# A change to a kernel

A Trainium2 kernel in raw Bass. Each change is traced through the code before it is run; then its result is given, and at the end why.

## The inputs

From the reference program:

~~~python
D_MODEL = 1024
BATCH = 1
SEQ = 512
DEPTH = 2
GRID_W = 64
CTX_LEN = 256
N_MOD = 9
D_FF = 2816
RMS_EPS = 1e-6
A_HEADS = 8
A_KV_HEADS = 2
A_HEAD_DIM = 64
WINDOW = 128
BLOCK = WINDOW
ROPE_BASE = 10000.0
B_HEADS = 4
B_DK = 64
B_DV = 128
B_GATE_RANK = 16
B_GATE_NORM = 16.0
B_CHUNK = 64
POOL_WINDOWS = (2, 4, 8, 16)
POOL_GROUP = D_MODEL // len(POOL_WINDOWS)
A_Q = A_HEADS * A_HEAD_DIM
A_KV = A_KV_HEADS * A_HEAD_DIM
B_QK = B_HEADS * B_DK
B_V = B_HEADS * B_DV
PROJ_SIZES = (A_Q, A_KV, A_KV, B_QK, B_QK, B_V, B_V, 2 * B_GATE_RANK)
PROJ_DIM = A_Q + 2 * A_KV + 2 * B_QK + 2 * B_V + 2 * B_GATE_RANK
MIX_OUT = A_Q + B_V
DEPTH_2 = 1
M_HEADS = 4
M_V_DIM = 128
M_QK_DIM = 64
M_CHUNK = 64
WINDOWS = (128, 512, 2048)
DILATIONS = (1, 4, 16)
ROT_DIM = A_HEAD_DIM // 4
ROPE_THETA = 500000.0
MIX_WIDTH = M_HEADS * M_V_DIM + A_HEADS * A_HEAD_DIM
IN_COLS = sum(IN_SPLITS)
HALF_STEP = 0.5
EPS = 1e-6
NEG_INF = -1e30
_drawn_inputs = setup_inputs
def setup_inputs(seed=0):
    out = dict(first_inputs(seed))
    for name, value in second_inputs(seed + 1).items():
        if name != "x":
            out[name + "_2"] = value
    return out
def setup_inputs(seed=0):
    import zlib
    import numpy as np
    out = dict(_drawn_inputs(seed))
    spreads = {}
    factors = {'b_mod': 3.782,
     'w_a2_f': 4.567,
     'b_a_f': 8.0,
     'w_a2_b': 3.524,
     'b_a_b': 8.0,
     'sink': 8.0,
     'gla_g': 7.691,
     'b_ada_2': 2.859,
     'g_ffn1_2': 8.0,
     'g_mix_2': 8.0,
     'g_q_2': 8.0,
     'g_k_2': 8.0,
     'g_mh_2': 64.0,
     'g_ffn2_2': 23.354,
     'g_final_2': 8.437}
    for name, (base, spread) in spreads.items():
        noise = np.random.default_rng([zlib.crc32(name.encode()), seed]).standard_normal(out[name].shape)
        drawn = base * np.exp(spread * noise) if base else spread * noise
        out[name] = jnp.asarray(drawn.astype(out[name].dtype))
    for name, factor in factors.items():
        out[name] = (out[name] * factor).astype(out[name].dtype)
    return out
~~~

## The kernel

This version passes the check below. Parts that the changes do not touch are left out, as marked.

~~~python
from collections import namedtuple
from contextlib import ExitStack
import numpy as np
import concourse.bass as bass
from concourse import mybir
F32 = mybir.dt.float32
F32R = mybir.dt.float32r
BF16 = mybir.dt.bfloat16
I32 = mybir.dt.int32
ALU = mybir.AluOpType
ACT = mybir.ActivationFunctionType
AXX = mybir.AxisListType.X
D = 1024
T = 512
# ... lines 15 to 19 left out
NUNIT = 5
# ... lines 21 to 32 left out
AQ, AK, AV, GQ, GK, GV, GR, GZ = 0, 4, 5, 6, 8, 10, 14, 18
MQ, MK, MV, MO, MG, DQ, DK, DV = 0, 2, 4, 8, 12, 13, 17, 21
NIN2 = 25
Tok = namedtuple("Tok", "sem value")
NONE = Tok(None, 0)
class Sig:
    def __init__(self, sem):
        self.sem, self.n = sem, 0
    def next(self, by=1):
        self.n += by
        return Tok(self.sem, self.n)
class Eng:
    def __init__(self, e):
        self.e, self.passed = e, {}
    def wait_ge(self, sem, value):
        if value > self.passed.get(id(sem), 0):
            self.e.wait_ge(sem, value)
            self.passed[id(sem)] = value
class Step:
    def tensor(self, pe):
        pass
    def scalar(self, act):
        pass
    def vector(self, dve):
        pass
# ... lines 58 to 67 left out
        self.landed = P.raw[self.slot].next(16)
        self.before, P.inslot[self.slot] = P.inslot[self.slot], self
        self.users = []
class Lent:
    def __init__(self, users):
        self.users = users
class LoadStep(Step):
    def __init__(self, ld):
        self.ld = ld
# ... lines 77 to 83 left out
    def __init__(self, P, name, view, src, by_act):
        self.view, self.src, self.by_act = view, src, by_act
        self.landed = P.s[name].next(16)
# ... lines 87 to 89 left out
    def scalar(self, act):
        if self.by_act:
            act.e.dma_start(self.view, self.src).then_inc(self.landed.sem, 16)
class Unit:
    def __init__(self, P, ld, ring):
        at = ring.places[ring.n % len(ring.places)]
        ring.n += 1
        self.ld = ld
        self.hi, self.lo = ring.WH[:, at, :], ring.WL[:, at, :]
        self.before, ring.at[at] = ring.at.get(at), self
        self.hi_done, self.lo_done = P.s["w_hi"].next(), P.s["w_lo"].next()
        ld.users = [self.hi_done, self.lo_done]
        self.used = NONE
class Ring:
    def __init__(self, WH, WL, places):
        self.WH, self.WL, self.places, self.n, self.at = WH, WL, list(places), 0, {}
    def shrink(self, n):
        size = len(self.places)
        order = [self.places[(self.n - 2 + i) % size] for i in range(size)]
# ... lines 109 to 111 left out
    def __init__(self, P, src, ring, loaded=None):
        self.load = None if loaded else LoadStep(Load(P, src))
        self.u = Unit(P, loaded or self.load.ld, ring)
# ... lines 115 to 123 left out
    def vector(self, dve):
        u = self.u
        dve.wait_ge(*u.hi_done)
        dve.e.tensor_tensor(u.lo, u.ld.view, u.hi.bitcast(F32), ALU.subtract).then_inc(u.lo_done.sem, 1)
def dense(pe, out, u, ws, x, wide, first, last, done=NONE):
# ... lines 129 to 140 left out
        self.P = P
        for _ in range(3):
            self.landed = P.s["const"].next(16)
        P.consts = self.landed
        self.silu = [P.s["cond"].next() for _ in range(3)]
        P.cond = self.silu[-1]
    def sync(self, sp):
        P = self.P
# ... lines 149 to 151 left out
    def tensor(self, pe):
        pe.wait_ge(*self.landed)
    def vector(self, dve):
        dve.wait_ge(*self.landed)
    def gpsimd(self, pool):
        pool.wait_ge(*self.landed)
    def scalar(self, act):
        act.wait_ge(*self.landed)
        for i, n in enumerate(("c", "c_ctx", "c_2")):
            act.e.activation(self.P.SC[:, :, i], self.P.vec(n, 0, 8), ACT.Silu).then_inc(self.silu[i].sem, 1)
class Diag(Step):
    def __init__(self, P, cond, dst):
        self.P, self.cond, self.dst = P, cond, dst
        self.done = P.s["sp_diag"].next()
    def vector(self, dve):
        P = self.P
# ... lines 168 to 172 left out
    def __init__(self, P, diag, half, bank, after=()):
        self.P, self.diag, self.bank, self.after = P, diag, bank, after
        self.dst = diag.dst[:, half * 512:(half + 1) * 512]
        self.summed, self.done = P.s["sp_mm"].next(), P.s["sp_out"].next()
    def tensor(self, pe):
        P = self.P
# ... lines 179 to 181 left out
        pe.e.matmul(P.banks[self.bank], P.ONE, self.dst, start=True, stop=True).then_inc(self.summed.sem, 1)
    def scalar(self, act):
        act.wait_ge(*self.summed)
        act.e.activation(self.dst, self.P.banks[self.bank], ACT.Copy).then_inc(self.done.sem, 1)
class ModRow:
    def __init__(self, P, blk, row):
        self.P, self.blk, self.row = P, blk, row
# ... lines 189 to 192 left out
    def __init__(self, r, f):
        r.ld[f] = Load(r.P, r.src[f])
        super().__init__(r.ld[f])
class ModDot(Step):
    def __init__(self, P, row, f, view, landed, conds):
        self.P, self.row, self.f, self.view, self.landed, self.conds = P, row, f, view, landed, conds
        self.free = P.dotfree[row % 2]
        self.before = P.dotted
        self.spread = [P.spread, P.spread_x]
        self.dump = P.DUMP[:, :]
        self.done = [P.s["mod_dot"].next() for _ in conds]
        P.dotted = self.done[-1]
# ... lines 205 to 215 left out
    def __init__(self, P, k, view, landed, nf):
        self.P, self.k, self.view, self.landed, self.nf = P, k, view, landed, nf
        self.done = P.s["mod_mm"].next()
    def tensor(self, pe):
        P, k = self.P, self.k
# ... lines 221 to 226 left out
class ModDone(Step):
    def __init__(self, P, blk, row, nc, done, nf=0, mul=NONE):
        self.P, self.blk, self.row, self.done, self.nf, self.mul = P, blk, row, done, nf, mul
        self.third, self.jj = row // 3, row % 3
        self.i = 3 * blk + self.third
        self.sums, self.ders = [], []
        for _ in range(nc):
# ... lines 234 to 238 left out
        P.modt[self.i, self.jj] = self.ders[-1] or self.sums[-1]
    def vector(self, dve):
        P, jj, third, blk, row = self.P, self.jj, self.third, self.blk, self.row
        bias = P.vec("b_mod" if blk < 2 else "b_ada_2", (blk if blk < 2 else 0) * 72 + 8 * row, 8)
# ... lines 243 to 245 left out
        for j in range(len(self.sums)):
            nf = self.nf
            M, R = P.MOD[:, self.i, j, 8 * jj:8 * jj + 8], P.DER[:, self.i, :, 8 * j:8 * j + 8]
# ... lines 249 to 262 left out
    def __init__(self, P):
        self.P, self.before = P, P.rooted
        P.rooted = self.done = P.s["root"].next()
    def scalar(self, act):
        P = self.P
        act.wait_ge(*self.before)
        act.e.activation(P.ROOT[:, 0:1], P.EPSC[0:6, :], ACT.Sqrt).then_inc(self.done.sem, 1)
class Sums:
    def __init__(self, P, w):
        self.P, self.w = P, w
        self.sq, self.add, self.free, self.ready = {}, {}, {}, {}
    def plan(self, k, ready):
        P = self.P
        self.free[k] = P.safree if k == 0 else P.sqfree[k % 2]
# ... lines 277 to 283 left out
    def square(self, act, k):
        P, w = self.P, self.w
        act.wait_ge(*self.ready[k])
        act.wait_ge(*self.free[k])
        dst = P.SA[:, 0:w] if k == 0 else P.SQ[:, k % 2, 0:w]
        act.e.activation(dst, P.XT[:, k, 0:w], ACT.Square).then_inc(self.sq[k].sem, 1)
        if k == 7:
            self.root.scalar(act)
    def late(self, dve, k):
# ... lines 293 to 297 left out
class SumX(Step):
    def __init__(self, P, k, landed):
        self.P, self.k, self.landed = P, k, landed
        self.free = P.xadd[k - 2] if k > 2 else (P.xadd[0] if k else NONE)
        self.sq = P.s["sum_sq"].next()
        self.last = P.xadd[k - 1] if k else NONE
        P.xadd[k] = P.s["x_add"].next() if k else self.sq
        P.sat = P.xadd[k]
        if k:
            P.sqfree[k % 2] = P.xadd[k]
    def scalar(self, act):
        P, k = self.P, self.k
# ... lines 310 to 312 left out
        act.e.activation(P.SQ[:, k % 2, :] if k else P.SA[:, :], P.XT[:, k, :], ACT.Square).then_inc(self.sq.sem, 1)
    def gpsimd(self, pool):
        P, k = self.P, self.k
        if k:
            pool.wait_ge(*self.sq)
            pool.wait_ge(*self.last)
            pool.e.tensor_tensor(P.SA[:, :], P.SA[:, :], P.SQ[:, k % 2, :], ALU.add).then_inc(P.xadd[k].sem, 1)
class Newton:
    def __init__(self, P, ss_ready):
        self.ready = ss_ready
        self.v, self.root = P.s["rs_dve"].next(), P.s["rs_act"].next()
        self.inv, self.half, self.prod, self.done = (P.s["rs_dve"].next() for _ in range(4))
    def scalar(self, act, R, V):
        act.wait_ge(*self.v)
        act.e.activation(R, V, ACT.Sqrt).then_inc(self.root.sem, 1)
    def vector(self, dve, R, V, ss, width):
# ... lines 329 to 335 left out
        dve.e.tensor_tensor(V, V, R, ALU.mult).then_inc(self.prod.sem, 1)
        dve.wait_ge(*self.prod)
        dve.e.scalar_tensor_tensor(R, V, 1.5, R, ALU.add, ALU.mult).then_inc(self.done.sem, 1)
class RstdSum(Step):
    def __init__(self, P, nq):
        self.P, self.nq = P, nq
# ... lines 342 to 344 left out
        P.factor = self.newton.done
    def tensor(self, pe):
        P = self.P
        out = P.banks[7][0:6, 256:384]
        pe.wait_ge(*self.sat)
        for q in range(self.nq):
            m = pe.e.matmul(out, P.Z11[:, 5 - q:11 - q], P.SA[:, q * 128:(q + 1) * 128], start=q == 0, stop=True,
                            skip_group_check=q > 0)
        m.then_inc(self.summed.sem, 1)
    def scalar(self, act):
        self.newton.scalar(act, self.P.R6[:, 0:128], self.P.R6[:, 128:256])
    def vector(self, dve):
        P = self.P
        self.newton.vector(dve, P.R6[:, 0:128], P.R6[:, 128:256], P.banks[7][0:6, 256:384], 1024)
class RstdSpread(Step):
    def __init__(self, P, nq):
        self.P, self.nq, self.ready, self.free = P, nq, P.factor, P.downfree
        P.rstd = self.done = P.s["rs_row"].next()
    def tensor(self, pe):
        P = self.P
# ... lines 365 to 367 left out
            m = pe.e.matmul(P.banks[4 + q // 4][:, (q % 4) * 128:(q % 4) * 128 + 128], P.SEL6[:, q, :],
                            P.R6[:, 0:128], start=True, stop=True)
        m.then_inc(self.done.sem, 1)
class H:
    def __init__(self, HH, HL, HC):
        self.HH, self.HL, self.HC = HH, HL, HC
        self.hi, self.lo = {}, {}
    def x(self, k, c0):
        return (self.HH[:, k, :], self.HL[:, k, :]) if c0 == 0 else self.HC[:, k, :]
    def wait(self, pe, k, c0):
# ... lines 378 to 387 stand in the diff
            c0 = segs[at[0]][0]
            h.hi[at[1], c0], h.lo[at[1], c0] = P.s["n_hi"].next(), P.s["n_lo"].next()
            self.free[at] = P.sqfree[at[1] % 2]
            P.sqfree[at[1] % 2] = h.lo[at[1], c0]
        P.downfree = self.scaled[self.order[-1]]
    def parts(self, n, k):
        c0, c1, j = self.segs[n]
        h = self.h
        hh, hl = (h.HH[:, k, :], h.HL[:, k, :]) if c0 == 0 else (h.HC[:, k, 0:TC], h.HC[:, k, TC:2 * TC])
        return c0, c1, j, self.P.SQ[:, k % 2, 0:c1 - c0], hh, hl
    def scalar(self, act):
        for t in self.after:
            act.wait_ge(*t)
        for n, k in self.order:
            c0, c1, j, t_, hh, hl = self.parts(n, k)
            act.wait_ge(*self.scaled[n, k])
            act.e.activation(hh, t_, ACT.Identity, bias=self.P.mod_b(self.mi, k, j)).then_inc(self.h.hi[k, c0].sem, 1)
    def vector(self, dve):
        P, h = self.P, self.h
        def low(n, k):
            c0, c1, j, t_, hh, hl = self.parts(n, k)
            dve.wait_ge(*h.hi[k, c0])
            dve.e.scalar_tensor_tensor(hl, t_, P.mod_b(self.mi, k, j), hh.bitcast(F32),
                                       ALU.add, ALU.subtract).then_inc(h.lo[k, c0].sem, 1)
        for t in self.after:
            dve.wait_ge(*t)
        dve.wait_ge(*self.rstd)
        dve.wait_ge(*P.modt[self.mi, 0])
        dve.wait_ge(*P.modt[self.mi, 1])
        for i, (n, k) in enumerate(self.order):
            c0, c1, j, t_, hh, hl = self.parts(n, k)
# ... lines 419 to 424 left out
class FinalNorm(Step):
    def __init__(self, P, gname, sums):
        self.P, self.gname, self.sums, self.rstd = P, gname, sums, P.rstd
        self.done = []
# ... lines 429 to 434 left out
        P.downfree = self.done[-1]
    def scalar(self, act):
        if self.sums:
            for k in range(8):
                self.sums.square(act, k)
    def vector(self, dve):
        P = self.P
        dve.wait_ge(*self.rstd)
# ... lines 443 to 448 left out
    def sync(self, sp):
        if not self.sums:
            for k in range(8):
                sp.wait_ge(*self.done[k])
                sp.e.dma_start(self.P.a["out"][:, k, :], self.P.XT[:, k, 0:T]).then_inc(self.P.stored.sem, 16)
# ... lines 454 to 456 left out
        self.P, self.mi, self.segs, self.h = P, mi, segs, h
# ... lines 458 to 460 left out
        sb = lambda n, s, dt: P.sb(ctx, P.name(n), s, dt)
        self.GH, self.GL = sb("GH", [128, self.NG, T], F32R), sb("GL", [128, self.NG, T], F32R)
        self.GC = sb("GC", [128, self.NG, 2 * TC], F32R) if two else None
        self.S = sb("S", [128, 2, self.w], F32)
# ... lines 465 to 473 left out
class Up(Step):
    def __init__(self, F, c, units):
        P = self.P = F.P
        self.F, self.c, self.units = F, c, units
        ns = len(F.segs)
        self.bank, self.free, self.done = {}, {}, {}
# ... lines 480 to 484 left out
        order = [(q, n) for n in range(ns) for q in range(2)] if c == 0 else [(q, n) for q in range(2) for n in range(ns)]
        for at in order:
# ... lines 487 to 489 left out
        self.copy, self.add, self.silu, self.mul, self.hi, self.lo, self.sfree, self.sxfree = ({} for _ in range(8))
# ... lines 491 to 512 left out
    def tensor(self, pe):
        F, P = self.F, self.P
# ... lines 515 to 534 left out
    def tiles(self, n):
        F, c = self.F, self.c
        c0, c1, j = F.segs[n]
# ... lines 538 to 542 left out
        F, P, c = self.F, self.P, self.c
# ... lines 544 to 562 left out
    def vector(self, dve):
        F, P = self.F, self.P
# ... lines 565 to 581 left out
class Down(Step):
    def __init__(self, F, fs, units, sums=None):
        P = self.P = F.P
        self.F, self.fs, self.units, self.sums = F, fs, units, sums
        self.bank, self.free, self.done, self.evac = {}, {}, {}, {}
# ... lines 587 to 601 left out
        P.downfree = F.dfree[b]
    def tensor(self, pe):
        F, P, fs = self.F, self.P, self.fs
# ... lines 605 to 615 left out
    def scalar(self, act):
        if self.sums:
            for d in range(8):
                self.sums.square(act, d)
    def vector(self, dve):
        F, P = self.F, self.P
# ... lines 622 to 633 left out
class Proj:
    def __init__(self, P, h, banks, side):
        self.P, self.h, self.banks, self.side = P, h, banks, side
        self.free = {b: NONE for b in banks}
# ... lines 638 to 640 left out
    def bank(self):
# ... lines 642 to 649 left out
        self.ch, self.u, self.c0, self.c1 = ch, unit, c0, c1
        self.b = pr.bank()
        self.free = pr.free[self.b]
        self.out = pr.P.banks[self.b]
        self.done = None
# ... lines 655 to 658 left out
        self.order = [(p, k) for p in parts for k in range(8)] if one else [
            (p, k) for at in (0, T) for k in range(8) for p in parts if p.c0 == at]
# ... lines 661 to 672 left out
class Evac(Step):
    def __init__(self, pr, p, dst, f, after=(), scale=1.0, bias=None, rows=None, XS=None):
        P = pr.P
        self.P, self.p, self.dst, self.f, self.after, self.scale, self.bias, self.rows = P, p, dst, f, after, scale, bias, rows
        self.ctx = p.c0 > 0
# ... lines 678 to 684 left out
        self.done = P.s["p_out"].next(self.n)
# ... lines 686 to 689 left out
    def scalar(self, act):
# ... lines 691 to 700 left out
        if self.n > 1:
            for g, dst in enumerate(self.dst):
                act.e.activation(dst, src[64 * g:64 * g + 36, :], self.f, bias=self.bias[g]).then_inc(self.done.sem, 1)
# ... lines 704 to 706 left out
    def vector(self, dve):
        if self.ctx:
            p = self.p
            dve.wait_ge(*p.done)
            dve.wait_ge(*self.copied)
# ... lines 712 to 714 left out
        P = self.P = pr.P
        self.x, self.ready, self.PR, self.RT, self.TMP, self.tables = x, ready, PR, RT, TMP, tables
        self.b, self.free = pr.sidebank()
        self.turned = P.s["side_mm"].next()
        self.sin, self.cos = P.s["rope"].next(), P.s["rope"].next()
        self.before = P.ropedone
        P.ropedone = self.done = P.s["rope"].next()
# ... lines 722 to 726 left out
        pe.e.matmul(self.P.banks[self.b], self.PR, self.x, start=True, stop=True).then_inc(self.turned.sem, 1)
# ... lines 728 to 736 left out
class Turn(Step):
    def __init__(self, pr, src, n, dst, ready, slot):
        P = self.P = pr.P
        self.src, self.n, self.dst, self.ready = src, n, dst, ready
        self.b, self.free = pr.sidebank()
        self.turned = P.vbfree[slot] = P.s["side_mm"].next()
        self.done = pr.sidefree[self.b] = P.s["turn"].next()
# ... lines 744 to 750 left out
    def vector(self, dve):
        dve.wait_ge(*self.turned)
        dve.e.tensor_copy(self.dst, self.P.banks[self.b][:, 0:self.n * 128].rearrange("p (n f) -> p n f", f=128)).then_inc(self.done.sem, 1)
class HiLo(Step):
    def __init__(self, P, x, hi, lo, ready, after=()):
        self.x, self.hi, self.lo, self.ready, self.after = x, hi, lo, ready, after
        self.hi_done, self.done = P.s["x_hi"].next(), P.s["x_lo"].next()
    def scalar(self, act):
        for t in list(self.ready) + list(self.after):
            act.wait_ge(*t)
        act.e.activation(self.hi, self.x, ACT.Copy).then_inc(self.hi_done.sem, 1)
    def vector(self, dve):
        dve.wait_ge(*self.hi_done)
        dve.e.tensor_tensor(self.lo, self.x, self.hi.bitcast(F32), ALU.subtract).then_inc(self.done.sem, 1)
class PoolLoad(Step):
    def __init__(self, P, name, pairs, after=()):
        self.pairs, self.after = pairs, after
        for _ in pairs:
            self.landed = P.s[name].next(16)
# ... lines 770 to 774 left out
class CopyTable(Step):
    def __init__(self, P, dst, src, landed):
        self.dst, self.src, self.landed = dst, src, landed
        self.done = P.s["table"].next()
    def scalar(self, act):
        act.wait_ge(*self.landed)
        act.e.activation(self.dst, self.src, ACT.Copy).then_inc(self.done.sem, 1)
class Mix:
    def __init__(self, MIX, MH, ML):
        self.MIX, self.MH, self.ML = MIX, MH, ML
        self.hi, self.lo, self.order = {}, {}, []
class MixSplit(Step):
# ... lines 787 to 791 left out
    def scalar(self, act):
# ... lines 793 to 795 left out
        for k in self.ks:
            act.e.activation(mix.MH[:, k, :], mix.MIX[:, k, :], ACT.Copy).then_inc(mix.hi[k].sem, 1)
    def vector(self, dve):
        mix = self.mix
        for k in self.ks:
            dve.wait_ge(*mix.hi[k])
            dve.e.tensor_tensor(mix.ML[:, k, :], mix.MIX[:, k, :], mix.MH[:, k, :].bitcast(F32),
                                ALU.subtract).then_inc(mix.lo[k].sem, 1)
class OutMM(Step):
# ... lines 805 to 812 left out
    def tensor(self, pe):
# ... lines 814 to 817 left out
        for i, k in enumerate(ms.order):
            pe.wait_ge(*ms.hi[k])
            pe.wait_ge(*ms.lo[k])
            dense(pe, self.P.banks[self.b], u, slice(k * 128, (k + 1) * 128), (ms.MH[:, k, :], ms.ML[:, k, :]), True,
                  i == 0, i == 7, self.done)
    def scalar(self, act):
        self.sums.square(act, self.d)
    def vector(self, dve):
        P = self.P
        x = P.XT[:, self.d, 0:T]
        dve.wait_ge(*self.done)
# ... lines 829 to 912 stand in the diff
        self.k, self.b = 2 * grp.g + o, grp.bank[o]
        self.evac = bfree[self.b] = P.s["out_add"].next()
        sums.plan(self.k, self.evac)
    def scalar(self, act):
        self.sums.square(act, self.k)
    def vector(self, dve):
        P = self.P
        x = P.XT[:, self.k, 0:T]
        dve.wait_ge(*self.grp.done[self.o])
        dve.wait_ge(*P.modt[self.mi, 2])
        dve.e.scalar_tensor_tensor(x, P.banks[self.b], P.mod_g(self.mi, self.k), x, ALU.mult, ALU.add).then_inc(self.evac.sem, 1)
        self.sums.late(dve, self.k)
# ... lines 925 to 938 left out
class WinSink(Step):
# ... lines 940 to 945 left out
    def tensor(self, pe):
        pe.wait_ge(*self.diag)
        P = self.w.P
        pe.e.matmul(P.banks[6][:, 0:8], P.ONE[0:8, :], self.w.SD, start=True, stop=True).then_inc(self.spread.sem, 1)
    def vector(self, dve):
# ... lines 951 to 954 left out
        dve.e.tensor_copy(w.SK.rearrange("p (j par) -> p par j", par=2),
                          P.banks[6][:, 0:8].rearrange("p (par j) -> p par j", par=2)).then_inc(self.copied.sem, 1)
        dve.wait_ge(*self.copied)
        dve.e.tensor_scalar(w.NSK, w.SK, -1.0, None, ALU.mult).then_inc(self.done.sem, 1)
class WinScore(Step):
# ... lines 960 to 972 left out
    def view(self, par):
        bl = Window.blocks(self.n)
        nk = 128 * len(bl)
        wide = self.w.P.wide[par]
        return bl, nk, wide, wide[:, 512 - nk:768]
    def tensor(self, pe):
# ... lines 979 to 983 left out
        def product(Q, K, first):
            for par in range(2):
                bl, nk, wide, view = self.view(par)
# ... lines 987 to 989 left out
            for par in range(2):
                wide, r = w.P.wide[par], slice(64 * par, 64 * par + 64)
# ... lines 992 to 995 left out
        for par in range(2):
            bl, nk, wide, view = self.view(par)
            for o, m, there in ((512 - nk, 0, n > 0), (384, 1, n < 3)):
                if there:
                    pe.e.matmul(wide[:, o:o + 128], w.IDB, w.ML[:, m * 128:(m + 1) * 128], start=False, stop=True,
                                skip_group_check=True)
# ... lines 1002 to 1015 left out
    def scalar(self, act):
        w, s = self.w, self.n % 2
        for par in range(2):
            hs = 2 * self.j + par
            bl, nk, wide, view = self.view(par)
# ... lines 1021 to 1072 left out
class WinPV(Step):
# ... lines 1074 to 1080 left out
    def tensor(self, pe):
# ... lines 1082 to 1088 left out
        for i, b in enumerate(bl):
            for par in range(2):
                r = slice(64 * par, 64 * par + 64)
                m = pe.e.matmul(P.banks[6][r, j * 128:(j + 1) * 128], w.VA[:, b, r],
                                w.PT[:, self.q % 2, par, i * 128:(i + 1) * 128], start=i == 0, stop=i == len(bl) - 1,
                                skip_group_check=True)
# ... lines 1095 to 1106 left out
    def scalar(self, act):
        w, s = self.w, self.n % 2
        act.wait_ge(*self.sink)
        act.e.activation(w.ES[:, s, :], w.ES[:, s, :], ACT.Exp).then_inc(self.sinkexp.sem, 1)
# ... lines 1111 to 1179 left out
    def __init__(self, g, after):
        self.g, self.after = g, after
        self.t = [g.P.s["gla_z"].next() for _ in range(4)]
        g.masks, g.zeros = self.t[1], self.t[3]
# ... lines 1184 to 1231 left out
    def __init__(self, g, d):
        self.g, self.d, self.gate = g, d, g.gate[d]
        self.ln, self.done = g.P.s["gla_act"].next(), g.P.s["gla_dve"].next()
        g.logs[d] = self
    def scalar(self, act):
        g = self.g
        act.wait_ge(*self.gate.exp)
        act.e.activation(g.GA[:, :, :], g.GA[:, :, :], ACT.Ln, bias=1.0).then_inc(self.ln.sem, 1)
# ... lines 1240 to 1246 left out
    def __init__(self, g, d, p):
        self.g, self.d, self.p, self.ready = g, d, p, g.logs[d].done
        self.done = g.P.s["gla_dve"].next()
        g.scan[d, p] = self
# ... lines 1251 to 1272 left out
    def __init__(self, g, d):
        self.g, self.d, self.q = g, d, g.exps[d]
        self.done = self.q.tq = g.P.s["gla_dve"].next()
    def vector(self, dve):
        g = self.g
        dve.wait_ge(*self.q.exp)
        dve.e.scalar_tensor_tensor(g.QT[:, self.d, :, :], g.GQt[:, :, :], 0.125, g.E, ALU.mult, ALU.mult).then_inc(self.done.sem, 1)
class GlaK(Step):
    def __init__(self, g, d):
        self.g, self.d, self.q = g, d, g.exps[d]
        self.exp = self.q.kexp = g.P.s["gla_act"].next()
    def scalar(self, act):
        g = self.g
        act.wait_ge(*self.q.tq)
        act.e.activation(g.E, g.GN[self.d][:, :, 0:T], ACT.Exp, scale=0.0625).then_inc(self.exp.sem, 1)
class GlaKMul(Step):
    def __init__(self, g, d):
        self.g, self.d, self.q = g, d, g.exps[d]
        self.done = self.q.tk = g.P.s["gla_dve"].next()
    def vector(self, dve):
        g = self.g
        dve.wait_ge(*self.q.kexp)
        dve.e.tensor_tensor(g.KT[:, self.d, :, :], g.GKt[:, :, 0:T], g.E, ALU.mult).then_inc(self.done.sem, 1)
class GlaDec(Step):
    def __init__(self, g, d):
        self.g, self.d = g, d
        self.done = g.P.s["gla_act"].next()
        g.dec = self.done
# ... lines 1301 to 1322 left out
    def __init__(self, g, d):
        self.g, self.d, self.ready = g, d, g.ended[d]
        self.done = g.endexp[d] = g.P.s["gla_act"].next()
    def scalar(self, act):
        x = self.g.KE[self.d][:, :, :]
        act.wait_ge(*self.ready)
        act.e.activation(x, x, ACT.Exp, scale=0.0625).then_inc(self.done.sem, 1)
class GlaKE(Step):
    def __init__(self, g, d):
        self.g, self.d, self.ready = g, d, g.endexp[d]
        self.done = g.kedone[d] = g.P.s["gla_dve"].next()
# ... lines 1334 to 1489 left out
    def __init__(self, g):
        self.g = g
        self.newton = Newton(g.P, g.outs[3].sum)
        g.factor = self.newton.done
    def scalar(self, act):
        self.newton.scalar(act, self.g.R, self.g.V)
    def vector(self, dve):
        self.newton.vector(dve, self.g.R, self.g.V, self.g.SS, 128)
# ... lines 1498 to 1581 left out
    def __init__(self, SQ, RS, TM, RT, PR, landed, gained):
        self.SQ, self.RS, self.TM, self.RT, self.PR, self.landed, self.gained = SQ, RS, TM, RT, PR, landed, gained
        self.sqfree = self.rsfree = self.tmpfree = NONE
class QGain(Step):
    def __init__(self, P, GQ8, after):
        self.P, self.GQ8, self.after = P, GQ8, after
        self.done = P.s["rope"].next()
    def vector(self, dve):
        for t in self.after:
            dve.wait_ge(*t)
        dve.e.tensor_scalar(self.GQ8, self.P.vec("g_q_2"), 0.125, None, ALU.mult).then_inc(self.done.sem, 1)
# ... lines 1593 to 1645 left out
    def __init__(self, m, ready):
        self.m, self.ready = m, ready
        self.t = [m.P.s["ml_act"].next() for _ in range(3)]
        m.gates = self.t[2]
# ... lines 1650 to 1662 left out
    def __init__(self, m):
        self.m = m
        self.t = [m.P.s["ml_dve"].next() for _ in range(4)]
        m.u = self.t[3]
# ... lines 1667 to 1678 left out
    def __init__(self, m):
        self.m = m
        self.t = [m.P.s["ml_dve"].next() for _ in range(3)]
        m.max = self.t[2]
# ... lines 1683 to 1691 left out
    def __init__(self, m):
        self.m = m
        m.em = m.P.s["ml_act"].next()
    def scalar(self, act):
        m = self.m
        act.wait_ge(*m.max)
        act.e.activation(m.EM, m.EM, ACT.Exp, scale=-1.0).then_inc(m.em.sem, 1)
# ... lines 1699 to 1712 left out
    def vector(self, dve):
        m = self.m
        dve.wait_ge(*self.turned)
        dve.e.tensor_copy(m.UT, m.P.banks[self.b][:, 0:144].rearrange("p (s h) -> p s h", h=36)).then_inc(self.copied.sem, 1)
# ... lines 1717 to 2144 left out
    def __init__(self, after):
        self.after = list(after)
    def tensor(self, pe):
        for t in self.after:
            pe.wait_ge(*t)
    def scalar(self, act):
        for t in self.after:
            act.wait_ge(*t)
    def vector(self, dve):
        for t in self.after:
            dve.wait_ge(*t)
# ... lines 2156 to 2159 left out
    def __init__(self, nc, ctx):
        super().__init__()
        self.nc, self.ctx = nc, ctx
# ... lines 2163 to 2165 left out
class Program:
    def __init__(self, nc, ctx, a):
# ... lines 2168 to 2191 left out
        WL = self.sb(ctx, "WL", [128, NUNIT, 1024], F32R)
# ... lines 2193 to 2205 left out
    def sb(self, ctx, name, shape, dt):
        self.address[name] = -(-self.nc.sbuf_base // 32) * 32
        return ctx.enter_context(self.nc.sbuf_tensor(name, shape, dt))
    def over_ring(self, name, shape, dt, offset):
        return self.nc.alloc_sbuf_tensor_at(self.name(name), shape, dt, offset=self.ring_at + offset)
    def at(self, name, shape, dt, address):
        return self.nc.alloc_sbuf_tensor_at(self.name(name), shape, dt, offset=address)
    def name(self, s):
        return f"{s}_{self.stage}"
# ... lines 2215 to 2217 left out
    def mod_a(self, i, k, j=0):
        return self.DER[:, i, 0, 8 * j + k:8 * j + k + 1]
    def mod_b(self, i, k, j=0):
        return self.MOD[:, i, j, k:k + 1]
    def mod_g(self, i, k, j=0):
        return self.DER[:, i, 2, 8 * j + k:8 * j + k + 1]
    def add(self, step):
        self.steps.append(step)
        return step
# ... lines 2227 to 2229 left out
    def split(self, srcs):
# ... lines 2231 to 2243 left out
    def stage_of(self, jobs, following):
        main = [j for j in jobs if isinstance(j[0], list)]
        units, self.units = self.units or self.split(main[0][0]), None
        at = 0
# ... lines 2248 to 2266 left out
    def start(self, units):
        a, nf = self.a, 6
        with ExitStack() as ctx:
# ... lines 2270 to 2277 left out
            def load_dot(i, by_act):
                at = feats[i]
# ... lines 2280 to 2292 left out
            mul = lambda k: self.add(ModMul(self, k, *muls[k], nf)).done
# ... lines 2294 to 2314 left out
    def rstd_of(self, nq):
        self.add(RstdSum(self, nq))
        self.add(RstdSpread(self, nq))
    def norm_tiles(self, ctx, two):
        sb = lambda n, s: self.sb(ctx, self.name(n), s, F32R)
        return H(sb("HH", [128, 8, T]), sb("HL", [128, 8, T]), sb("HC", [128, 8, 2 * TC]) if two else None)
# ... lines 2321 to 2326 left out
    def ffn(self, mi, segs, wi, wo, after, following, blk=None, rows=(), early=()):
        with self.scope() as ctx:
# ... lines 2329 to 2331 left out
            F = Ffn(self, ctx, mi, segs, self.norm_split(ctx, mi, segs, after, ready=bool(early)))
# ... lines 2333 to 2397 left out
    def out_products(self, mi, w, mix, bfree, following):
        sums = Sums(self, T)
        def job(d):
            def run(units):
                self.over = self.add(OutMM(self, mi, mix, d, units[0], bfree, sums)).done
            return ([w[d]], run)
        self.stage_of([job(d) for d in range(8)], following)
    def side_by_side(self, *parts, extra=0):
        parts, n = list(parts), 0
        while parts:
            n += 1
            parts = [g for g in parts if next(g, "end") != "end"]
# ... lines 2410 to 2439 stand in the diff
        with self.scope() as outer:
            sb = lambda n, s, dt=F32: self.sb(outer, self.name(n), s, dt)
            MIX = sb("MIX", [128, 8, T])
            QA, GRt = MIX[:, 0:4, :], MIX[:, 4:8, :]
            KA, VA = sb("KA", [128, W]), sb("VA", [128, 6, 128])
            GQt, GKt = sb("GQt", [128, 2, T]), sb("GKt", [128, 2, W])
            rounded = lambda n, shape, over: self.at(n, shape, F32R, self.address[over])
            KH, KL = rounded("KH", [128, W], "SA"), rounded("KL", [128, W], self.name("KA"))
            QL, ML = rounded("QL", [128, 4, T], self.name("MIX")), rounded("ML", [128, 8, T], self.name("MIX"))
# ... lines 2449 to 2456 left out
            with ExitStack() as ctx:
# ... lines 2458 to 2484 left out
                def evac(p):
                    ch, c0, c1 = p.ch, p.c0, p.c1
# ... lines 2487 to 2515 left out
                order = [GZ, AV, AK] + list(range(GK, GR)) + [0, 1, 2, 3] + list(range(GR, GZ)) + [GQ, GQ + 1]
# ... lines 2517 to 2525 left out
            QH = self.at("QH", [128, 4, T], F32R, low)
# ... lines 2527 to 2544 left out
    def window(self, w, QA):
# ... lines 2546 to 2549 left out
        last = len(w.pairs)
# ... lines 2551 to 2620 left out
    def mixer_hybrid(self, mi, after, following):
        a = self.a
        with self.scope() as outer:
            sb = lambda n, s, dt=F32: self.sb(outer, self.name(n), s, dt)
            rounded = lambda n, shape, address: self.at(n, shape, F32R, address)
            at = lambda n: self.address[n] if n in self.address else self.address[self.name(n)]
# ... lines 2627 to 2632 left out
            QH, KH = (rounded(n, [128, 4, T], at("RAW") + (2 + 2 * i) * 4096) for i, n in enumerate(("QH", "KH")))
            QL, KL = rounded("QL", [128, 4, T], at("MIX") + 8192), rounded("KL", [128, 4, T], at("DKt"))
# ... lines 2635 to 2638 left out
            with ExitStack() as ctx:
# ... lines 2640 to 2675 left out
                def evac(p):
# ... lines 2677 to 2686 left out
                    elif ch == MG:
                        o = VOFF["gate_bias_2"]
                        self.follow(lag, gates(out([G[0:36, g, :] for g in range(2)], ACT.Identity, after=after,
                                                   bias=[self.VT[0:36, o + g:o + g + 1] for g in range(2)])))
# ... lines 2691 to 2698 left out
                order = [DQ, DV, MG, DV + 1, DQ + 1, DV + 2, DV + 3, DQ + 2, MQ, MQ + 1, DQ + 3, MK, MK + 1]
# ... lines 2700 to 2717 left out
    def mlstm(self, m, w, mix, w_out):
# ... lines 2719 to 2733 left out
        last = self.add(MlSum(m, before))
# ... lines 2735 to 2762 left out
        for h in range(5):
            yield
            if factor:
                last = self.add(MlOut(m, factor)).done
# ... lines 2767 to 2772 left out
    def dilated(self, w):
        last = len(w.pairs)
# ... lines 2775 to 2844 left out
def cols(w):
    k, n = w.shape
    return np.ascontiguousarray(w.reshape(k // 128, 128, n // 128, 128).transpose(2, 1, 0, 3)).reshape(n // 128, 128, k)
def feat(v):
    return np.ascontiguousarray(v.reshape(-1, 128).T)
def halves(x):
    w = np.ascontiguousarray(x.astype(np.float32)).view(np.uint32)
    return np.ascontiguousarray((w >> 16).astype(np.uint16)).view(np.float32)
def constants():
    k = {}
    one = np.ones((128, 128), np.float32)
    idn = np.eye(128, dtype=np.float32)
    z = np.zeros((128, 12), np.float32)
    z[:, 5], z[:, 11] = 1.0, EPS
# ... lines 2859 to 2869 stand in the diff
    y = np.arange(896)[None, :] - 384 - i
    near = [(np.abs(y) % d == 0) & (np.abs(y) // d <= 64) for d in (1, 4, 16)]
    count = near[0].astype(np.float32) + near[1] + near[2]
    add = np.where(count > 0, 0.0, -BIG)
    k["cb"] = np.concatenate([idn, left, right], axis=1).astype(np.float32)
    k["dil"] = halves(np.concatenate([idn, add, count], axis=1))
    pos = np.arange(T)
    f = np.float32(10000.0) ** (-np.arange(16, dtype=np.float32) / np.float32(16))
    ang = [(pos // 64).astype(np.float32)[:, None] * f, (pos % 64).astype(np.float32)[:, None] * f]
    head = np.concatenate([np.concatenate([t_, t_], axis=1) for t_ in ang], axis=1).T
    ang = np.concatenate([head, head], axis=0)
    k["rope1"] = np.ascontiguousarray(np.stack([np.cos(ang), np.sin(ang)], axis=1).astype(np.float32))
# ... lines 2882 to 2983 left out
~~~

## The check

Each version is built for the chip and then run in the instruction-level simulator with its race detector on. The run must end, and the outputs must be finite and agree with the reference within bounds. A version can fail by a data race, a semaphore race, a deadlock, NaN or inf, wrong values, a read of memory that it has not written, or a refusal by the build. The simulator fills memory that was never written with NaN and refuses most reads of bytes that still belong to an earlier tile. The race detector takes semaphore waits and drains, with what follows from them, as order. Queue order serves between TensorE's matmuls and transposes, except in the row-tile case below; on another engine it does not order a compute instruction's write after an earlier compute instruction's read, whatever the distance. It also counts as data races, when nothing orders them, two engines on one PSUM bank and 32-partition quadrant, reads included; two matmuls from different row tiles of one tiling mode into one bank and quadrant; and two Pool instructions in which different Q7 cores both read or both write the same 16 partitions, the cores being counted from each operand's start partition. A wait on an engine's compute instruction covers its earlier compute instructions. Most reads of SBUF or PSUM bytes last written under another tensor's name are refused, padding included.

## Change 1, to the kernel above

~~~diff
--- before.py
+++ after.py
@@ -378,10 +378,10 @@
         pe.wait_ge(*self.hi[k, c0])
         pe.wait_ge(*self.lo[k, c0])
 class NormSplit(Step):
-    def __init__(self, P, mi, segs, h, after):
+    def __init__(self, P, mi, segs, h, after, ks=range(8)):
         self.P, self.mi, self.segs, self.h, self.after = P, mi, segs, h, after
         self.rstd = P.rstd
-        self.order = [(n, k) for n in range(len(segs)) for k in range(8)]
+        self.order = [(n, k) for n in range(len(segs)) for k in ks]
         self.free, self.scaled = {}, {}
         for at in self.order:
             self.scaled[at] = P.s["n_mul"].next()
@@ -829,84 +829,51 @@
         dve.wait_ge(*P.modt[self.mi, 2])
         dve.e.scalar_tensor_tensor(x, P.banks[self.b], P.mod_g(self.mi, self.d), x, ALU.mult, ALU.add).then_inc(self.evac.sem, 1)
         self.sums.late(dve, self.d)
-class PoolH(Step):
-    def __init__(self, P, mi, H, TT, PAD, after):
-        self.P, self.mi, self.H, self.TT, self.PAD, self.after = P, mi, H, TT, PAD, after
-        self.rstd = P.rstd
-        self.zero = [P.s["pool_z"].next() for _ in range(2)]
-        self.mul = [P.s["n_mul"].next() for _ in range(8)]
-        self.h = [P.s["n_hi"].next() for _ in range(8)]
-        P.downfree = self.mul[-1]
-    def scalar(self, act):
-        for t in self.after:
-            act.wait_ge(*t)
-        for k in range(8):
-            act.wait_ge(*self.mul[k])
-            act.e.activation(self.H[:, k, self.PAD:self.PAD + T], self.TT[:, k % 2, :], ACT.Identity,
-                             bias=self.P.mod_b(self.mi, k)).then_inc(self.h[k].sem, 1)
-    def vector(self, dve):
-        P = self.P
-        for t in self.after:
-            dve.wait_ge(*t)
-        dve.e.memset(self.H[:, :, 0:self.PAD], 0.0).then_inc(self.zero[0].sem, 1)
-        dve.e.memset(self.H[:, :, self.PAD + T:2 * self.PAD + T], 0.0).then_inc(self.zero[1].sem, 1)
-        dve.wait_ge(*self.rstd)
-        dve.wait_ge(*P.modt[self.mi, 0])
-        dve.wait_ge(*P.modt[self.mi, 1])
-        for k in range(8):
-            if k > 1:
-                dve.wait_ge(*self.h[k - 2])
-            dve.e.scalar_tensor_tensor(self.TT[:, k % 2, :], P.XT[:, k, 0:T], P.mod_a(self.mi, k), P.banks[4][:, 0:T],
-                                       ALU.mult, ALU.mult).then_inc(self.mul[k].sem, 1)
-class PoolGroup(Step):
-    def __init__(self, P, ph, g, tiles, landed, plfree, bfree):
-        self.P, self.ph, self.g, self.tiles, self.landed = P, ph, g, tiles, landed
-        self.n = 3 + min(g, 3)
-        self.t = [P.s["pool_dve"].next() for _ in range(self.n)]
-        self.plfree = plfree.get(g - 2, NONE)
-        self.bank = [2 * (g % 2) + o for o in range(2)]
+class PoolProd(Step):
+    def __init__(self, P, h, g, WH, WL, split, zfree):
+        self.P, self.h, self.g, self.WH, self.WL, self.split = P, h, g, WH, WL, split
+        self.free = zfree.get(g - 2, NONE)
+        self.out = P.wide[g % 2]
+        self.done = P.s["group"].next()
+    def tensor(self, pe):
+        h, g = self.h, self.g
+        pe.wait_ge(*self.free)
+        pe.wait_ge(*self.split.done)
+        for b in range(4):
+            t, out = slice(b * 128, b * 128 + 128), self.out[:, b * 256:b * 256 + 256]
+            for i in range(2):
+                k = 2 * g + i
+                h.wait(pe, k, 0)
+                pe.e.matmul(out, h.HH[:, k, t], self.WH[:, g, i, :], start=i == 0, stop=False)
+                pe.e.matmul(out, h.HL[:, k, t], self.WH[:, g, i, :], start=False, stop=False)
+                m = pe.e.matmul(out, h.HH[:, k, t], self.WL[:, g, i, :], start=False, stop=i == 1)
+        m.then_inc(self.done.sem, 1)
+class PoolCopy(Step):
+    def __init__(self, P, prod, Z, zfree, ztile):
+        self.prod, self.dst, self.used = prod, Z[:, prod.g % 2, :], ztile.get(prod.g - 2, NONE)
+        self.done = zfree[prod.g] = P.s["pool_act"].next()
+    def scalar(self, act):
+        act.wait_ge(*self.prod.done)
+        act.wait_ge(*self.used)
+        act.e.activation(self.dst, self.prod.out[:, :], ACT.Copy).then_inc(self.done.sem, 1)
+class PoolMean(Step):
+    def __init__(self, P, copy, M, landed, ztile, bfree):
+        self.P, self.copy, self.g, self.M, self.landed = P, copy, copy.prod.g, M, landed
+        self.bank = [5 + (2 * self.g + o) % 3 for o in range(2)]
         self.free = [bfree.get(b, NONE) for b in self.bank]
         self.done = [P.s["group"].next() for _ in range(2)]
-        plfree[g] = self.done[1]
-    def tensor(self, pe):
-        P, PL, WP = self.P, self.tiles["PL"], self.tiles["WP"]
-        pe.wait_ge(*self.t[-1])
+        ztile[self.g] = self.done[1]
+    def tensor(self, pe):
+        pe.wait_ge(*self.copy.done)
         pe.wait_ge(*self.landed)
+        z = self.copy.dst
         for o in range(2):
             pe.wait_ge(*self.free[o])
-            for i in range(2):
-                m = pe.e.matmul(P.banks[self.bank[o]], WP[:, self.g, i, o * 128:(o + 1) * 128], PL[:, self.g % 2, i, :],
-                                start=i == 0, stop=i == 1)
+            for b in range(4):
+                lo, hi = max(0, 128 * b - 8), min(T, 128 * b + 136)
+                m = pe.e.matmul(self.P.banks[self.bank[o]][:, lo:hi], z[:, b * 256 + o * 128:b * 256 + o * 128 + 128],
+                                self.M[:, self.g, b, 0:hi - lo], start=b == 0, stop=True, skip_group_check=b > 0)
             m.then_inc(self.done[o].sem, 1)
-    def vector(self, dve):
-        g, ph, t = self.g, self.ph, self.t
-        P2, P4, P8, PL, CNT = (self.tiles[n] for n in ("P2", "P4", "P8", "PL", "CNT"))
-        PAD = ph.PAD
-        w = T + 2 * PAD
-        h = lambda lo, hi: ph.H[:, 2 * g:2 * g + 2, lo:hi]
-        for x in (ph.h[2 * g], ph.h[2 * g + 1], ph.zero[0], ph.zero[1]):
-            dve.wait_ge(*x)
-        dve.e.tensor_tensor(P2[:, :, 1:w], h(0, w - 1), h(1, w), ALU.add).then_inc(t[0].sem, 1)
-        S, i = P2, 1
-        if g >= 1:
-            dve.wait_ge(*t[0])
-            dve.e.tensor_tensor(P4[:, :, 2:w - 1], P2[:, :, 1:w - 2], P2[:, :, 3:w], ALU.add).then_inc(t[1].sem, 1)
-            S, i = P4, 2
-        if g >= 2:
-            dve.wait_ge(*t[1])
-            dve.e.tensor_tensor(P8[:, :, 4:w - 3], P4[:, :, 2:w - 5], P4[:, :, 6:w - 1], ALU.add).then_inc(t[2].sem, 1)
-            S, i = P8, 3
-        if g >= 3:
-            dve.wait_ge(*t[2])
-            dve.e.tensor_tensor(P2[:, :, 8:8 + T], P8[:, :, 4:4 + T], P8[:, :, 12:12 + T], ALU.add).then_inc(t[3].sem, 1)
-            S, i = P2, 4
-        p = PL[:, g % 2, :, :]
-        dve.wait_ge(*t[i - 1])
-        dve.wait_ge(*self.landed)
-        dve.wait_ge(*self.plfree)
-        dve.e.tensor_tensor(p, S[:, :, PAD:PAD + T], CNT[:, g:g + 1, :].broadcast_to([128, 2, T]), ALU.mult).then_inc(t[i].sem, 1)
-        dve.wait_ge(*t[i])
-        dve.e.tensor_tensor(p, p, h(PAD, PAD + T), ALU.subtract).then_inc(t[i + 1].sem, 1)
 class PoolAdd(Step):
     def __init__(self, P, mi, grp, o, bfree, sums):
         self.P, self.mi, self.grp, self.o, self.sums = P, mi, grp, o, sums
@@ -2410,30 +2377,45 @@
             if extra and n % extra == 0 and len(parts) == 2:
                 next(parts[-1], None)
     def mixer_pool(self, mi, after, following):
-        PAD = 8
-        w = T + 2 * PAD
         a = self.a
         with self.scope() as ctx:
+            sb = lambda n, s: self.sb(ctx, self.name(n), s, F32)
+            WP, M, Z = sb("WP", [128, 4, 2, 256]), sb("BAND", [128, 4, 4, 144]), sb("Z", [128, 2, 1024])
+            WPH = self.sb(ctx, self.name("WPH"), [128, 4, 2, 256], F32R)
+            WPL = self.at("WPL", [128, 4, 2, 256], F32R, self.address[self.name("WP")])
+            weights = self.add(PoolLoad(self, "pool_w", [(WP[:, :, :, :], a["pool_w"])], after)).landed
+            band = self.add(PoolLoad(self, "pool_in", [(M[:, :, :, :], a["pool_band"])], after)).landed
+            h = self.norm_tiles(ctx, False)
+            self.rstd_of(T // 128)
+            split = self.add(HiLo(self, WP[:, :, :, :], WPH[:, :, :, :], WPL[:, :, :, :], [weights]))
+            sums = Sums(self, T)
+            zfree, ztile, bfree, prods, copies, means = {}, {}, {}, {}, {}, {}
+            def prod(g):
+                self.add(NormSplit(self, mi, [(0, T, 0)], h, after, (2 * g, 2 * g + 1)))
+                prods[g] = self.add(PoolProd(self, h, g, WPH, WPL, split, zfree))
+            def copy(g):
+                copies[g] = self.add(PoolCopy(self, prods[g], Z, zfree, ztile))
+            def mean(g):
+                means[g] = self.add(PoolMean(self, copies[g], M, band, ztile, bfree))
+            def add(g):
+                return [self.add(PoolAdd(self, mi, means[g], o, bfree, sums)) for o in range(2)][1]
+            prod(0)
+            prod(1)
+            copy(0)
+            mean(0)
+            prod(2)
+            copy(1)
+            prod(3)
+            add(0)
+            mean(1)
+            copy(2)
+            add(1)
+            mean(2)
+            copy(3)
             self.units = self.split(following)
-            sb = lambda n, s: self.sb(ctx, self.name(n), s, F32)
-            hp = sb("H", [128, 8, w])
-            tiles = {n: sb(n, [128, 2, w]) for n in ("P2", "P4", "P8")}
-            tiles["PL"], tiles["CNT"], tiles["WP"] = sb("PL", [128, 2, 2, T]), sb("CNT", [128, 4, T]), sb("WP", [128, 4, 2, 256])
-            load = self.add(PoolLoad(self, "pool_in", [(tiles["CNT"][:, :, :], a["pool_cnt"]),
-                                                       (tiles["WP"][:, :, :, :], a["pool_w"])], after))
-            TT = sb("TN", [128, 2, T])
-            self.rstd_of(T // 128)
-            ph = self.add(PoolH(self, mi, hp, TT, PAD, after))
-            sums = Sums(self, T)
-            plfree, bfree, late = {}, {}, []
-            for g in range(4):
-                grp = self.add(PoolGroup(self, ph, g, tiles, load.landed, plfree, bfree))
-                for x in late:
-                    for o in range(2):
-                        self.add(PoolAdd(self, mi, x, o, bfree, sums))
-                late = [grp]
-            for o in range(2):
-                last = self.add(PoolAdd(self, mi, grp, o, bfree, sums))
+            add(2)
+            mean(3)
+            last = add(3)
         return [last.evac]
     def mixer_ab(self, mi, after, following):
         a = self.a
@@ -2859,11 +2841,14 @@
     k["sel6"] = np.ascontiguousarray(np.broadcast_to(np.eye(6, dtype=np.float32)[:, :, None], (6, 6, 128)))
     k["consts"] = np.concatenate([one, idn, z], axis=1)
     t = np.arange(T)
-    cnt = []
-    for w in (2, 4, 8, 16):
+    band = np.zeros((128, 4, 4, 144), np.float32)
+    for g, w in enumerate((2, 4, 8, 16)):
         lo, hi = np.maximum(t - w // 2, 0), np.minimum(t + (w - w // 2), T)
-        cnt.append(1.0 / (hi - lo))
-    k["pool_cnt"] = np.ascontiguousarray(np.broadcast_to(np.array(cnt, np.float32)[None], (128, 4, T)))
+        m = ((t[:, None] >= lo) & (t[:, None] < hi)) * (1.0 / (hi - lo)) - np.eye(T)
+        for n in range(4):
+            c0, c1 = max(0, 128 * n - 8), min(T, 128 * n + 136)
+            band[:, g, n, 0:c1 - c0] = m[128 * n:128 * n + 128, c0:c1]
+    k["pool_band"] = band
     i, j = np.arange(128)[:, None], np.arange(128)[None, :]
     left = np.where(j >= i, 0.0, -BIG)
     right = np.where(j <= i, 0.0, -BIG)
~~~

### Trace

**1. Inventory.**
- `NormSplit` gains `ks`, so its `order` can cover two features at a time. It touches `XT`, `SQ`, `HH`, `HL`, bank 4 and the `n_mul`/`n_hi`/`n_lo` semaphores.
- `PoolH` and `PoolGroup` go, with their pads, `TT`, `P2/P4/P8`, `PL` and `CNT`.
- `PoolProd` multiplies h by W (F32R) into `P.wide[g % 2]` and increments `group`.
- `PoolCopy` copies `wide` to `Z[:, g % 2]` and increments `pool_act`.
- `PoolMean` multiplies Z by a band matrix (F32) into banks 5 to 7 and increments `group` twice.
- `mixer_pool` has new tiles, `WPL` over `WP`, a hand-ordered pipeline and a later `self.split(following)`.
- `constants` swaps `pool_cnt` for `pool_band`, [128,4,4,144].

**2. Algebra of the band.** The old result was W applied to (window mean − h). The new one computes z[t,o] = Σ h·W, then Σ_t z[t,o]·m[t,t']. `lo` and `hi` are indexed by the second axis, and so is `1.0 / (hi - lo)`; `np.eye(T)` subtracts h. For w=2 the window is t'−1..t', as the old `P2` had it. For w=16 and block n, t' runs from 128n−7 to 128n+135, inside 128n−8..128n+136. Widths are 136, 144, 144, 136, which fit 144. `0:hi - lo` in `PoolMean` matches `0:c1 - c0`. The values agree.

**3. Shapes in `PoolProd`.** The stationary operand is `h.HH[:, k, t]`, 128 features by 128 tokens. The moving operand is `WH[:, g, i, :]`, 256 wide. The output is [128,256] at column b*256. Each b lies inside one 2 KiB bank: 0 and 256 in the first, 512 and 768 in the second. All operands are F32R, written by ACT or DVE under F32R names. Three products (hi·hi, lo·hi, hi·lo) leave out only lo·lo, which is small.

**4. Does b=1's `start` destroy b=0?** The Trainium skill's PSUM page says a first matmul clears the bank's written bits, not its data. For b=0 six matmuls run, with start only at i=0 and stop at i=1's last. Then b=1 clears bits, but b=0 accumulates no further, so its data stands.

**5. Accumulation in `PoolMean`.** b=0 starts and writes columns 0..135. b=1 writes 120..263 without start, adding on 120..135 and overwriting on 136..263, whose bits are clear. b=2 covers 248..391 and b=3 covers 376..511. Every column is written, and the two outputs o are in different banks. This is the rule that `start=b == 0` needs.

**6. The in-place split.** `HiLo` has no `after` here. ACT waits for `weights`, and that DMA comes from `PoolLoad`, which is given `after`, so the write of `WPH` follows it. DVE waits `hi_done`, then reads `WP` and `WPH` and writes `WPL` at `WP`'s address. Elements coincide exactly. Fp32 `tensor_tensor` has no two-port mode, so no second half is written early. `ML` over `MIX` has the same form. PE reads `WPL` only after `split.done`, under the name that wrote it. Three free dimensions, 4, 2 and 256, fit a three-pair pattern.

**7. Construction-time tokens.** Do the `.get` calls find real tokens?
- prod(2) needs `zfree[0]`: copy(0) is earlier. prod(3) needs `zfree[1]`: copy(1) is earlier.
- copy(2) needs `ztile[0]`, from mean(0). copy(3) needs `ztile[1]`, from mean(1), also earlier.
- Banks: mean(0) 5,6; mean(1) 7,5; mean(2) 6,7; mean(3) 5,6.
- mean(1) needs `bfree[5]` from add(0). mean(2) needs 6 from add(0) and 7 from add(1). mean(3) needs 5 from add(1) and 6 from add(2).

Each add is constructed before the mean that needs it, so none falls to `NONE` wrongly.

**8. Semaphore values.** `group` is incremented by PE only: prod0=1, prod1=2, mean0=3,4, prod2=5, prod3=6, mean1=7,8, mean2=9,10, mean3=11,12, relative to its start. PE issues in step order, which is the `next()` order. `pool_act` belongs to ACT alone. The two DMAs have separate semaphores, so neither can meet the other's wait.

**9. Deadlock.** ACT runs split, norm0, norm1, copy0, norm2, copy1, norm3, squares of add0, copy2, squares of add1, copy3, squares of add2, squares of add3. copy0 needs prod0, which precedes mean0 on PE. The squares of add0 need DVE's evac, which needs mean0, which needs copy0. The squares of add1 need mean1, which needs copy1 and add0's evac. copy3 needs prod3 and mean1. PE's mean3 needs copy3 and add2's first evac, which needs mean2. Every edge points backwards in step order. The moved `split(following)` is an independent weight preparation; its body is left out, and no printed line makes pool work depend on a later unit.

**10. First use of banks 5, 6 and 7.** The `NONE` tokens need earlier readers finished. `RstdSum.tensor` waits `self.sat`, set in left-out lines but named for the sum over the updated x, which follows the preceding evacuations. Bank 7's columns are read by DVE in `Newton`; `RstdSpread` holds `P.factor` as its `ready`, its wait being unprinted. Independently, PE's `h.wait` follows `scaled`, which DVE issues after `dve.wait_ge(*self.rstd)` and the Newton result. Bank 4 holds rstd for nq=4 and is not among the mean banks. The mapping of `P.wide` is unprinted. `Window` uses its columns through 767 beside bank 6, consistent with two-bank tensors in banks 0 to 3.

**11. `SQ` and `XT` sharing.** `NormSplit` uses `SQ`, unlike the old `TT`. All four are constructed before add(0), so `Sums.plan` finds `sqfree` holding the `lo` tokens of features 6 and 7. Those cover DVE's reads, and ACT's reads through `h.hi`. DVE writes `XT[k]` only after mean, copy, prod, `h.wait` and `scaled`, so its own earlier read is ordered. Lines 419 to 424 are left out; `enumerate(self.order)` suggests they step through `order`, which suits pairs.

**12. `Z` and PSUM turnover.** copy(2) overwrites Z slot 0 after mean0's last matmul, through `self.used`. prod(2) rewrites wide[0] after copy0. After the mixer, `P.downfree` is `scaled` of k=7, the last read of bank 4. The returned `last.evac` follows every mean and copy.

**13. Space.** Old tiles: 16896+12672+8192+8192+8192+4096 = 58240 bytes. New: 8192+9216+8192+8192+32768 = 66560, growth 8320. `mixer_ab` under the same program holds MIX 16384, KA and VA 6144, GQt and GKt 10240, and has two-segment norm tiles of 49152 available to it. The pool scope is thus unlikely to be the peak. The full total cannot be formed.

**14. Weighing.** No fault is met in the printed lines. The riskiest new access is `PoolMean`'s reuse of banks 5 to 7 across groups, closed by `pe.wait_ge(*self.free[o])` with adds constructed ahead. Left over are the unseen definition of `P.wide` and the declaration of `pool_band`. The forecast is a pass.

Verdict before the run: it passes the check (chance of passing: 83 in 100).

### Result

The version passed the check. It also gave the right result on a Trainium2 chip.

## Why change 1 passed

A near version failed with a data race:

~~~text
PsumBankConflict: PSUM bank conflict (core 0): PE WRITE(ps2) and the earlier DVE READ(ps2) both use PSUM bank 5, partitions 0-31, and nothing orders them: the earlier instruction is DVE instruction #1393 and engine PE is only synchronized with DVE instructions through #1388.
[cut]
~~~

From that version to this one:

~~~diff
--- before.py
+++ after.py
@@ -849,25 +849,28 @@
                 m = pe.e.matmul(out, h.HH[:, k, t], self.WL[:, g, i, :], start=False, stop=i == 1)
         m.then_inc(self.done.sem, 1)
+class PoolCopy(Step):
+    def __init__(self, P, prod, Z, zfree, ztile):
+        self.prod, self.dst, self.used = prod, Z[:, prod.g % 2, :], ztile.get(prod.g - 2, NONE)
+        self.done = zfree[prod.g] = P.s["pool_act"].next()
+    def scalar(self, act):
+        act.wait_ge(*self.prod.done)
+        act.wait_ge(*self.used)
+        act.e.activation(self.dst, self.prod.out[:, :], ACT.Copy).then_inc(self.done.sem, 1)
 class PoolMean(Step):
-    def __init__(self, P, prod, Z, M, landed, zfree, ztile, bfree):
-        self.P, self.prod, self.g, self.Z, self.M, self.landed = P, prod, prod.g, Z, M, landed
-        self.zused = ztile.get(self.g - 2, NONE)
-        self.copied = zfree[self.g] = P.s["pool_act"].next()
+    def __init__(self, P, copy, M, landed, ztile, bfree):
+        self.P, self.copy, self.g, self.M, self.landed = P, copy, copy.prod.g, M, landed
         self.bank = [5 + (2 * self.g + o) % 3 for o in range(2)]
         self.free = [bfree.get(b, NONE) for b in self.bank]
         self.done = [P.s["group"].next() for _ in range(2)]
         ztile[self.g] = self.done[1]
-    def scalar(self, act):
-        act.wait_ge(*self.prod.done)
-        act.wait_ge(*self.zused)
-        act.e.activation(self.Z[:, self.g % 2, :], self.prod.out[:, :], ACT.Copy).then_inc(self.copied.sem, 1)
-    def tensor(self, pe):
-        pe.wait_ge(*self.copied)
+    def tensor(self, pe):
+        pe.wait_ge(*self.copy.done)
         pe.wait_ge(*self.landed)
+        z = self.copy.dst
         for o in range(2):
             pe.wait_ge(*self.free[o])
             for b in range(4):
                 lo, hi = max(0, 128 * b - 8), min(T, 128 * b + 136)
-                m = pe.e.matmul(self.P.banks[self.bank[o]][:, lo:hi], self.Z[:, self.g % 2, b * 256 + o * 128:b * 256 + o * 128 + 128],
+                m = pe.e.matmul(self.P.banks[self.bank[o]][:, lo:hi], z[:, b * 256 + o * 128:b * 256 + o * 128 + 128],
                                 self.M[:, self.g, b, 0:hi - lo], start=b == 0, stop=True, skip_group_check=b > 0)
             m.then_inc(self.done[o].sem, 1)
@@ -2387,24 +2390,30 @@
             split = self.add(HiLo(self, WP[:, :, :, :], WPH[:, :, :, :], WPL[:, :, :, :], [weights]))
             sums = Sums(self, T)
-            zfree, ztile, bfree, prods, means = {}, {}, {}, {}, {}
+            zfree, ztile, bfree, prods, copies, means = {}, {}, {}, {}, {}, {}
             def prod(g):
                 self.add(NormSplit(self, mi, [(0, T, 0)], h, after, (2 * g, 2 * g + 1)))
                 prods[g] = self.add(PoolProd(self, h, g, WPH, WPL, split, zfree))
+            def copy(g):
+                copies[g] = self.add(PoolCopy(self, prods[g], Z, zfree, ztile))
             def mean(g):
-                means[g] = self.add(PoolMean(self, prods[g], Z, M, band, zfree, ztile, bfree))
+                means[g] = self.add(PoolMean(self, copies[g], M, band, ztile, bfree))
             def add(g):
                 return [self.add(PoolAdd(self, mi, means[g], o, bfree, sums)) for o in range(2)][1]
             prod(0)
             prod(1)
+            copy(0)
             mean(0)
             prod(2)
-            mean(1)
+            copy(1)
             prod(3)
             add(0)
+            mean(1)
+            copy(2)
+            add(1)
             mean(2)
-            add(1)
-            mean(3)
+            copy(3)
             self.units = self.split(following)
             add(2)
+            mean(3)
             last = add(3)
         return [last.evac]
~~~

The riskiest access is the rotation of banks 5 to 7. `5 + (2 * self.g + o) % 3` gives groups 0 to 3 the pairs 5,6; 7,5; 6,7; 5,6. PE must not write a bank before DVE's `PoolAdd` has read it.

The direct guard is `bfree.get(b, NONE)`, looked up when the step is constructed. It works only if the last `PoolAdd` on that bank was constructed earlier. Here `add(0)` precedes `mean(1)`, `add(1)` precedes `mean(2)` and `add(2)` precedes `mean(3)`, so `pe.wait_ge(*self.free[o])` carries the right token.

The near version called `mean(1)` before `add(0)`, so bank 5 got `NONE` and no wait. The message reports a PE write and an unordered earlier DVE read on bank 5. The likely pair is `mean(1)`'s second output and `add(0)`'s first read, though the message names neither step. Its `mean(2)` likewise lacked bank 7's token, and `mean(3)` held bank 6's token from `add(0)` instead of `add(2)`; neither was shown by the run.

Splitting out `PoolCopy` lets `copy(1)` stay ahead of `prod(3)`, which needs `zfree[1]`, while `mean(1)` moves behind `add(0)`. The construction-order rule comes from the code; the bank and quadrant rule is in the message and the Trainium skill's PSUM page.

The trace in hindsight. The forecast was right. Step 7 decided it: it listed the bank pairs and checked that each `PoolAdd` is constructed before the `PoolMean` that reuses its bank. Step 10 rested on left-out lines for the first use of banks 5 to 7, for the wait in `RstdSpread` and for `P.wide`. Steps 9, 11 and 13 leaned on the unseen `split`, the unseen norm loop and an incomplete space total. The simulator pass settles these doubts, and the declaration of `pool_band`, for the check; the separate chip run gave the right result there.

To carry over. When steps in a hand-ordered pipeline fetch their wait tokens from a dictionary with a `NONE` default, list for each reused PSUM bank its last reader and check that this reader is constructed before the next writer.
